# A change to a kernel

A Trainium2 kernel in raw Bass. Each change is traced through the code before it is run; then its result is given, and at the end why.

## The inputs

From the reference program:

~~~python
D_MODEL = 1024
BATCH = 1
SEQ = 256
DEPTH = 2
PLE_DIM = 256
D_FF = 2752
M_HEADS = 4
M_HEAD_DIM = 256
M_WIDTH = M_HEADS * M_HEAD_DIM
M_CHUNK = 64
CONV_K = 4
A_Q_HEADS = 16
A_KV_HEADS = 4
A_HEAD_DIM = 64
A_GROUP = A_Q_HEADS // A_KV_HEADS
A_WIDTH = A_Q_HEADS * A_HEAD_DIM
A_KV_WIDTH = A_KV_HEADS * A_HEAD_DIM
WINDOW = 128
A_BLOCK = 128
EPS = 1e-6
N_IN = 4 * M_WIDTH + 2 * M_HEADS + A_WIDTH + 2 * A_KV_WIDTH + 2 * D_MODEL
D_MIX = D_MODEL
A_DIM = D_MIX // 4
A_GROUPS = 4
A_CHUNK = 128
B_HEAD_DIM = 128
B_DIM = D_MIX // 2
B_HEADS = B_DIM // B_HEAD_DIM
B_CONV = 4
B_CHUNK = 64
C_HEAD_DIM = 64
C_DIM = D_MIX - A_DIM - B_DIM
C_HEADS = C_DIM // C_HEAD_DIM
C_CONFIGS = ((128, 1), (512, 4), (2048, 16))
C_QBLOCK = 128
ROPE_THETA = 10000.0
IN_SIZES = (A_DIM, A_DIM, 3 * B_DIM, B_DIM, B_HEADS, B_HEADS, C_DIM, C_DIM, C_DIM)
D_IN = sum(IN_SIZES)
D_FF_2 = ((8 * D_MODEL // 3 + 127) // 128) * 128
N_EXPERTS = 8
TOP_K = 2
N_DENSE = (DEPTH + 1) // 2
def setup_inputs(seed=0):
    out = dict(first_inputs(seed))
    for name, value in second_inputs(seed + 1).items():
        if name != "x":
            out[name + "_2"] = value
    return out
def setup_inputs(seed=0):
    import zlib
    import numpy as np
    out = dict(_drawn_inputs(seed))
    spreads = {}
    factors = {'ffn1_norm': 2.697,
     'm_conv_b': 8.0,
     'm_igate_b': 46.714,
     'm_out_norm': 3.387,
     'a_q_norm': 8.0,
     'a_k_norm': 6.312,
     'a_sinks': 31.293,
     'ple_norm': 4.234,
     'a_ln_g_2': 26.464,
     'a_ln_b_2': 25.271,
     'a_bs_2': 22.019,
     'b_norm_g_2': 7.558}
    for name, (base, spread) in spreads.items():
        noise = np.random.default_rng([zlib.crc32(name.encode()), seed]).standard_normal(out[name].shape)
        drawn = base * np.exp(spread * noise) if base else spread * noise
        out[name] = __import__('jax').numpy.asarray(drawn.astype(out[name].dtype))
    for name, factor in factors.items():
        out[name] = (out[name] * factor).astype(out[name].dtype)
    return out
~~~

## The kernel

This version passes the check below. Parts that the changes do not touch are left out, as marked.

~~~python
from contextlib import ExitStack, contextmanager
import numpy as np
import concourse.bass as bass
from concourse import mybir
F32 = mybir.dt.float32
F32R = mybir.dt.float32r
U32 = mybir.dt.uint32
ALU = mybir.AluOpType
ACT = mybir.ActivationFunctionType
AX = mybir.AxisListType
P = 128
T = 256
# ... lines 13 to 116 left out
        host, one, two = halves(k)
# ... lines 118 to 153 left out
for _name, _w in (("rot", 128), ("cos", 256), ("sin", 256), ("level", 7 * 128), ("causal", 128),
# ... lines 155 to 158 left out
def constants():
    a = np.arange(P)
    row, col = a[:, None], a[None, :]
    one = np.zeros((P, N_CONST), np.float32)
# ... lines 163 to 166 left out
    put(one, CONST, "blk", (row // 64 == col // 64) * 1.0)
    put(one, CONST, "swap", (row == (col + 64) % P) * 1.0)
    put(one, CONST, "iota", np.broadcast_to(np.arange(8.0), (P, 8)))
    put(one, CONST, "tri", np.where(row > col, BIG, 0.0))
    put(one, CONST, "up", np.where(col > row, -BIG, 0.0))
    put(one, CONST, "anti", np.where(col <= row, -BIG, 0.0))
# ... lines 173 to 183 left out
    for l in range(7):
        b = 1 << l
        lev.append(((row // (2 * b) == col // (2 * b)) & (col // b % 2 == 1) & (row // b % 2 == 0)) * 1.0)
    put(two, CONST2, "level", np.concatenate(lev, 1))
    put(two, CONST2, "causal", (row <= col) * 1.0)
    masks, counts = [], []
    for b, kb in ((0, 0), (1, 0), (1, 1)):
        rel = (b * P + row) - (kb * P + col)
# ... lines 192 to 205 left out
    def add(self, key, k=1):
        self.n[key] = self.get(key) + k
        return self.n[key]
# ... lines 209 to 211 left out
    def next(self, name, k=1):
        return self.at(name, self.add(("seen", name), k))
    def one(self, name):
        self.add(("made", name))
        return 1
# ... lines 217 to 232 left out
act_step dve_step act_full dve_full act_free dve_free
# ... lines 234 to 239 left out
tab_in gmlp_in gv_arg gv_std top_logits col_ready bc_ready dt_arg dt_ready ec_arg ec_ready g_ready xt_ready x_new ml_ready y_ready
# ... lines 241 to 243 left out
def build(nc, stream, experts, x_t, p_t, params, rows_w, small_w, const, const2, gmlp_w, out, layers1=LAYERS, layers2=LAYERS):
# ... lines 245 to 249 left out
    with ctx:
# ... lines 251 to 259 left out
        S = {name: ctx.enter_context(nc.semaphore(name)) for name in SEMS}
# ... lines 261 to 277 left out
        acc = ps("acc", 4)
        actb = ps("actb", 2)
        dveb = ps("dveb", 2)
# ... lines 281 to 354 left out
        col = cut(16, at=17792)
# ... lines 356 to 463 left out
        def _(pool):
# ... lines 465 to 468 left out
            for l in range(layers2):
                pool.wait_ge(S["mt_ready"], l + 1)
                for level in range(1, 7):
                    if level > 1:
                        pool.wait_ge(S["y_ready"], 12 * l + 2 * (level - 1))
                    for ch in range(2):
                        o = slice(ch * 512, (ch + 1) * 512)
                        nc.gpsimd.tensor_tensor(MLT[:, o].rearrange("p (h t) -> p h t", h=4),
                                                MT[:, o].rearrange("p (h t) -> p h t", h=4),
                                                t2("level", level * P, P).unsqueeze(1).to_broadcast([P, 4, P]),
                                                ALU.mult).then_inc(S["ml_ready"], 1)
        @block.tensor
        def _(pe):
# ... lines 482 to 489 left out
            def unit(who, freed_by):
                k = c.get(who + "_unit")
                c.add(who + "_unit")
                if (who, k % 2) in owner:
                    name, v = owner[who, k % 2]
                    pe.wait_ge(S[name], c.at(name, v))
                owner[who, k % 2] = (freed_by, c.add(("frees", freed_by)))
                return bank_of[who][:, k % 2, :]
# ... lines 498 to 636 left out
            def moe():
# ... lines 638 to 641 left out
                def gate_up(k):
                    i = k // CHUNKS
                    w = [slab(), None]
                    for b in range(BLOCKS[i]):
                        last = b == BLOCKS[i] - 1
                        if b and PACKED[i]:
                            c.add(("frees", "half_sum"))
# ... lines 649 to 841 left out
            def layer1(l):
# ... lines 843 to 926 left out
                mm(bank, c1("blk"), sqa[:, 0:512], True, True).then_inc(S["act_full"], 1)
                query_sums(unit("dve", "rq0_out"), 0).then_inc(S["rq_full"], 1)
                for i in range(M_HEADS):
# ... lines 930 to 940 left out
                    else:
# ... lines 942 to 948 left out
                        m.then_inc(S["act_full"], 1)
# ... lines 950 to 972 left out
                c.add(("frees", "sg_ready"))
# ... lines 974 to 990 left out
                for b in range(2):
                    for dh in range(2):
# ... lines 993 to 995 left out
                        m.then_inc(S["act_full" if 2 * b + dh < 3 else "slab_used"], 1)
# ... lines 997 to 999 left out
                for j in range(2):
                    row_tiles(x2v, 2 * j, j == 0, False)
                last_rows([(x2v, 4, None), (x2v, 6, None)], u3 if l + 1 < layers1 else ht3, 2)
            def scores(b, q, k, who="dve", full="dve_full"):
                n = (b + 1) * P
                for half in range(2):
                    r = slice(half * HEAD, (half + 1) * HEAD)
                    bank = unit(who, "sc_masked")
                    for j in range(2):
                        hh = 2 * j + half
                        last = mm(bank[:, j * n:(j + 1) * n], q(hh)[r, b * P:(b + 1) * P], k(hh)[r, 0:n], True, True)
                    last.then_inc(S[full], 1)
            def turn_probs(i, nk, who="act", full="act_full"):
                pe.wait_ge(S["as_p"], c.next("as_p"))
                for kb in range(nk):
                    bank = unit(who, "pt_ready")
                    sc = gain[:, (i % 2) * 1024:(i % 2) * 1024 + 4 * nk * P].rearrange("p (h k) -> p h k", h=4)
                    for hh in range(4):
                        last = pe.transpose(bank[:, hh * P:(hh + 1) * P], sc[:, hh, kb * P:(kb + 1) * P], c1("ident"))
                    last.then_inc(S[full], 1)
            def attend(i, nk, kv, v, pt, who="dve", full="dve_full"):
                pe.wait_ge(S["pt_ready"], c.next("pt_ready", nk))
                bank = unit(who, "ha_ready")
                for hh in range(4):
                    r = (hh % 2) * HEAD
                    for kb in range(nk):
                        last = mm(bank[r:r + HEAD, (hh // 2) * P:(hh // 2 + 1) * P],
                                  v[:, kb * T + kv(hh) * HEAD:kb * T + (kv(hh) + 1) * HEAD],
                                  pt[:, kb * 512 + hh * P:kb * 512 + (hh + 1) * P], kb == 0, kb == nk - 1)
                last.then_inc(S[full], 1)
            def four(bank, lhs, rhs):
                for h in range(4):
                    last = mm(bank[:, h * P:(h + 1) * P], lhs(h), rhs(h), True, True)
                return last
            def ph(t, ch, h):
                return t[:, (4 * ch + h) * P:(4 * ch + h + 1) * P]
            def at_chunk(t, tile, ch):
                return t[:, tile * T + ch * P:tile * T + (ch + 1) * P]
            def layer2(l):
                hh = lambda t, h: t[:, h * P:(h + 1) * P]
                def project_into(bank):
                    h, low = slab()
                    for m in range(2):
                        for k in range(KT):
                            a = k * WIDE + m * P
                            last = mm3(bank[:, m * T:(m + 1) * T], h[:, a:a + P], low[:, a:a + P],
                                       x2v[:, 0, k, :], x2v[:, 1, k, :], k == 0, k == KT - 1)
                    last.then_inc(S["slab_used"], 1)
                def broadcast(bank, pair, first):
                    for j in range(2):
                        m = mm(bank[:, j * T:(j + 1) * T], pick_row(4, 2 * pair + j), rows2[0:4, first:first + T], True, True)
                    return m
                def sums(bank, src):
                    for h in range(4):
                        for ch in range(2):
                            m = mm(bank[:, 4 * ch + h:4 * ch + h + 1], at_chunk(src[h // 2], h % 2, ch), ones[:, 0:1], True, True)
                    return m
                def products(src, ch):
                    bank = unit("dve", "g_ready")
                    four(bank, lambda h: at_chunk(qkvc, 4 + h, ch), lambda h: at_chunk(qkvc, src + h, ch))\
                        .then_inc(S["dve_full"], 1)
                def turned(src, ch):
                    bank = unit("dve", "rv_ready")
                    for h in range(4):
                        last = pe.transpose(bank[:, h * P:(h + 1) * P], at_chunk(qkvc, src + h, ch), c1("ident"))
                    last.then_inc(S["dve_full"], 1)
                def block_scores(b):
                    scores(b, lambda hh: cqk[:, (hh // 2) * T:(hh // 2 + 1) * T],
                           lambda hh: cqk[:, (2 + hh // 2) * T:(3 + hh // 2) * T], "att", "at_full")
                def turn_out(ch):
                    pe.wait_ge(S["ot_ready"], c.next("ot_ready"))
                    assert c.get("dve_unit") % 2 == 0
                    bank = unit("dve", "yp_ready")
                    for h in range(4):
                        m = pe.transpose(hh(bank, h), ph(OT, ch, h), c1("ident"))
                    m.then_inc(S["t_full"], 1)
                first = c.get("dve_unit")
                assert first % 2 == 0 and c.get("act_unit") % 2 == 0
                pe.wait_ge(S["x2_ready"], c.next("x2_ready", 4))
                small_weights(unit("dve", "dve_free"))
# ... lines 1080 to 1092 stand in the diff
                pe.wait_ge(S["sq_ready"], c.next("sq_ready", 2))
                sums(acc[:, 2, :], (U[:, 0:512], U[:, 512:1024])).then_inc(S["ksum_full"], 1)
                pe.wait_ge(S["qk_ready"], c.next("qk_ready", 2))
                products(4, 0)
                products(4, 1)
                project("act", "cqk_ready", x2v, tokens=True)
                pe.wait_ge(S["rk_ready"], c.next("rk_ready"))
                for ch in range(2):
                    last = pe.transpose(acc[0:4, 3, ch * P:(ch + 1) * P], rkc[:, 4 * ch:4 * ch + 4], c1("ident"))
                last.then_inc(S["rkt_full"], 1)
                pe.wait_ge(S["cqk_ready"], c.next("cqk_ready", 2))
                for j in range(2):
                    mm(acc[:, j, :], t2("rot"), cqk[:, j * 512:(j + 1) * 512], True, True).then_inc(S["rope_full"], 1)
                project("dve", "conv_done")
                pe.wait_ge(S["bk_ready"], c.next("bk_ready"))
                for pair in range(2):
                    broadcast(unit("act", "bc_ready"), pair, 2 * T).then_inc(S["act_full"], 1)
                project("dve", "conv_done")
                c.add("att_unit", c.get("att_unit") % 2)
                for ch in range(2):
                    pe.wait_ge(S["xt_ready"], c.next("xt_ready"))
                    bank = unit("act", "x_first")
                    for h in range(4):
                        last = pe.transpose(bank[:, h * P:(h + 1) * P], ph(XT, ch, h), c1("ident"))
                    last.then_inc(S["act_full"], 1)
                pe.wait_ge(S["x_first"], c.next("x_first", 2))
                for level in range(1, 7):
                    for ch in range(2):
                        pe.wait_ge(S["ml_ready"], c.next("ml_ready"))
                        bank = unit("act", "y_ready")
                        four(bank, lambda h: ph(MLT, ch, h), lambda h: ph(X, ch, h)).then_inc(S["act_full"], 1)
                    if level == 1:
                        project("act", "gelu_ready", x2v, tokens=True)
                        pe.wait_ge(S["rope_ready"], c.next("rope_ready", 2))
                        block_scores(0)
                    if level == 2:
                        project_into(acc[:, 2, :])
                        pe.wait_ge(S["sq_ready"], c.next("sq_ready", 2))
                        sums(acc[:, 3, :], qsq).then_inc(S["qsum_full"], 1)
                    if level == 3:
                        pe.wait_ge(S["qs_ready"], c.next("qs_ready"))
                        project_into(acc[:, 3, :])
                        c.add(("frees", "conv_done"), 2)
                        block_scores(1)
                    if level == 4:
                        pe.wait_ge(S["qk_ready"], c.next("qk_ready", 2))
                        products(0, 0)
                        products(0, 1)
                        project("act", "gelu_ready", x2v, tokens=True)
                    if level == 5:
                        pe.wait_ge(S["gv_ready"], c.next("gv_ready"))
                        bank = unit("dve", "ya_ready")
                        for tt in range(2):
                            for g in range(4):
                                last = mm(bank[:, tt * T + g * HEAD:tt * T + (g + 1) * HEAD],
                                          gmw[:, g * P:(g + 1) * P],
                                          gtok[:, tt * T + g * HEAD:tt * T + (g + 1) * HEAD], True, True)
                        last.then_inc(S["dve_full"], 1)
                        turn_probs(0, 1, "att", "aT_full")
                        project("act", "silz_ready", x2v, tokens=True)
                    if level == 6:
                        pe.wait_ge(S["ya_ready"], c.next("ya_ready"))
                        bank = unit("dve", "yp_ready")
                        for ft in range(2):
                            for tt in range(2):
                                last = pe.transpose(bank[:, ft * T + tt * P:ft * T + (tt + 1) * P],
                                                    utok[:, tt * T + ft * P:tt * T + (ft + 1) * P], c1("ident"))
                        last.then_inc(S["dve_full"], 1)
                        pe.wait_ge(S["qk_ready"], c.next("qk_ready", 2))
                        turned(8, 0)
                        turned(8, 1)
                        pe.wait_ge(S["cqk_ready"], c.next("cqk_ready"))
                        attend(0, 1, lambda hh: hh, cv, ptb2[0], "att", "at_full")
                        turned(4, 0)
                        turned(4, 1)
                        turn_probs(1, 2, "att", "aT_full")
                    for ch in range(2):
                        pe.wait_ge(S["y_ready"], c.next("y_ready"))
                        if level < 6:
                            bank = unit("dve", "x_new")
                            four(bank, lambda h: ph(XT, ch, h), lambda h: ph(Y, ch, h)).then_inc(S["dve_full"], 1)
                        bank = unit("dve", "x_new")
                        four(bank, lambda h: ph(Y, ch, h), lambda h: ph(XT, ch, h)).then_inc(S["dve_full"], 1)
                    if level == 6:
                        attend(1, 2, lambda hh: hh, cv, ptb2[1], "att", "at_full")
                    pe.wait_ge(S["x_new"], c.next("x_new", 4 if level < 6 else 2))
                pe.wait_ge(S["rv_ready"], c.next("rv_ready", 4))
                for ch in range(2):
                    bank = unit("dve", "u_got")
                    four(bank, lambda h: ph(XT, ch, h), lambda h: ph(RV, ch, h)).then_inc(S["dve_full"], 1)
                bank = unit("act", "wt_ready")
                four(bank, lambda h: hh(RK, h), lambda h: ph(XT, 1, h)).then_inc(S["act_full"], 1)
                project("act", "silz_ready", x2v, tokens=True)
                pe.wait_ge(S["u_got"], c.next("u_got", 2))
                bank = unit("act", "st_ready")
                four(bank, lambda h: hh(KD, h), lambda h: ph(Uc, 0, h)).then_inc(S["act_full"], 1)
                assert (c.get("dve_unit") - first) % 2 == 0
                bank = unit("dve", "ot_ready")
                four(bank, lambda h: ph(AT, 0, h), lambda h: ph(Uc, 0, h)).then_inc(S["o_full"], 1)
                pe.wait_ge(S["yp_ready"], c.next("yp_ready"))
                pe.wait_ge(S["ha_ready"], c.at("ha_ready", 2 * (l + 1)))
                row_tiles(x2mv, 2 * OUT_ORDER[0], True, False)
                pe.wait_ge(S["wt_ready"], c.next("wt_ready"))
                pe.wait_ge(S["st_ready"], c.next("st_ready"))
                bank = unit("dve", "vn_ready")
                four(bank, lambda h: hh(WT, h), lambda h: hh(St, h)).then_inc(S["dve_full"], 1)
                turn_out(0)
                row_tiles(x2mv, 2 * OUT_ORDER[1], False, False)
                pe.wait_ge(S["vn_ready"], c.next("vn_ready"))
                pe.wait_ge(S["qd_ready"], c.next("qd_ready"))
                bank = unit("dve", "ot_ready")
                for h in range(4):
                    mm(hh(bank, h), hh(QD, h), hh(St, h), True, False)
                    last = mm(hh(bank, h), ph(AT, 1, h), hh(VN, h), False, True)
                last.then_inc(S["o_full"], 1)
                w = [slab(), slab()]
                for b in range(2):
                    if b:
                        turn_out(1)
                    pe.wait_ge(S["yp_ready"], c.next("yp_ready"))
                    for j in range(2):
                        for dh in range(2):
                            for f in range(2):
                                m = by_tokens(acc[:, 2 * b + dh, :], x2mv, 2 * OUT_ORDER[2 + j] + f, b, w[j],
                                              f * D + dh * 512, 512, False, j == 1 and f == 1)
                            if j == 1 and 2 * b + dh < 3:
                                m.then_inc(S["acc_full"], 1)
                        if b:
                            m.then_inc(S["slab_used"], 1)
                c.align()
                turn_block(ht3, 0)
                if l == LAYERS - 1:
                    pe.wait_ge(S["sw_ready"], c.next("sw_ready"))
                    logits(0)
                    turn_block(ht3, 1)
                    logits(1)
                    route()
                    moe()
                else:
                    ffn(ht3, CHUNKS, ht3, 2)
                    turn_block(ht3, 1)
            def logits(t):
                pe.wait_ge(S["x2_ready"], c.next("x2_ready", 2))
                for k in range(KT):
                    o = k * EXPERTS
                    hi, lo = (x2v[:, j, k, t * P:(t + 1) * P] for j in range(2))
                    m = mm3(acc[:, 0, 8 * t:8 * t + 8], hi, lo, swh[:, o:o + EXPERTS], swl[:, o:o + EXPERTS],
                            k == 0, k == KT - 1)
                m.then_inc(S["top_logits"], 1)
            def route():
                pe.wait_ge(S["sel_ready"], c.next("sel_ready"))
                bank = unit("dve", "dve_free")
                sel = comb[:, 16:32]
                mm(bank[:, 0:8], t2("causal"), sel[:, 0:8], True, True)
                mm(bank[:, 8:16], ones[:, 0:P], sel[:, 0:8], True, False)
                mm(bank[:, 8:16], t2("causal"), sel[:, 8:16], False, True)
                mm(bank[:, 16:24], ones[:, 0:P], sel[:, 0:8], True, False)
                mm(bank[:, 16:24], ones[:, 0:P], sel[:, 8:16], False, True).then_inc(S["dve_full"], 1)
            pe.wait_ge(S["setup_done"], c.at("setup_done", 1))
            pe.wait_ge(S["setup_in"], 32)
            for l in range(layers1):
                layer1(l)
            turn_block(ht3, 1)
            if layers2:
                pe.wait_ge(S["tab_in"], 16)
            for l in range(layers2):
                c.block = 1
                layer2(l)
        @block.scalar
        def _(act):
# ... lines 1263 to 1321 left out
            def bank_in(full=None):
                k = c.get("act_unit")
                c.add("act_unit")
                if full is None:
                    act.wait_ge(S["act_full"], c.next("act_full"))
                else:
                    act.wait_ge(S["slab_used"], c.at("slab_used", full + 1))
                return actb[:, k % 2, :]
# ... lines 1330 to 1563 left out
            def layer1(l):
# ... lines 1565 to 1695 left out
                for i in range(M_HEADS):
                    n = take()
                    if i == 0:
                        s = stdbuf()
                        go(s, bank_in(), ACT.Sqrt, bias=eps[:, 0:1], scale=1.0 / HEAD).then_inc(S["std_ready"], c.one("std_ready"))
# ... lines 1701 to 1727 left out
                    else:
                        go(gcol[:, 0:16], bank_in()[:, 0:16], ACT.Copy).then_inc(S["act_free"], c.one("act_free"))
# ... lines 1730 to 1803 left out
                def projected(b):
                    for dh in range(2):
                        bank = bank_in(n if 2 * b + dh == 3 else None)
# ... lines 1807 to 1812 left out
                x_hi(1)
                projected(1)
                ahead(n + 2)
                roots(0, 2)
                if l + 1 == layers1 and layers2:
                    act.dma_start(gmw, gmlp_w[0]).then_inc(S["gmlp_in"], 16)
                if l + 1 < LAYERS:
                    load_gain()
                table(ACT.Sigmoid)
                for j in range(3):
                    slab()
                take()
                act.wait_ge(S["rinv_ready"], c.next("rinv_ready"))
                c.add(("seen", "acc_full"), 9)
            def gates_in(b):
                for dh in range(2):
                    if 2 * b + dh < 3:
                        act.wait_ge(S["acc_full"], c.next("acc_full"))
                    else:
                        act.wait_ge(S["slab_used"], c.at("slab_used", c.get("slab")))
                    go(piece(sgp.rearrange("p (b d) -> p b d", b=2), b, dh), acc[:, 2 * b + dh, :], ACT.Sigmoid,
                       scale=rinv_t[:, b:b + 1]).then_inc(S["sp_ready"], c.one("sp_ready"))
            def layer2(l):
                def take():
                    return c.slab()
                def tap(n, j, t, bank):
                    act.wait_ge(S["slab_used"], c.at("slab_used", n + 1))
                    for f in range(2):
                        last = go(cacc2[:, t * 512 + f * T:t * 512 + (f + 1) * T], bank[:, f * T:(f + 1) * T], ACT.Copy,
                                  scale=prm("conv_w_2", l, 36 + 2 * j + f))
                    last.then_inc(S["tap_ready"], c.one("tap_ready"))
                def conv_silu(j, t, sq=None):
                    act.wait_ge(S["conv_done"], c.next("conv_done"))
                    d = qkvc[:, j * 512:(j + 1) * 512]
                    go(d, cacc2[:, t * 512:(t + 1) * 512], ACT.Silu).then_inc(S["qk_ready"], c.one("qk_ready"))
                    if sq is not None:
                        act.wait_ge(S["qk_ready"], c.own("qk_ready"))
                        go(sq, d, ACT.Square).then_inc(S["sq_ready"], c.one("sq_ready"))
                def spread(part, pair, bank):
                    go(BC.rearrange("p (h w t) -> p h w t", h=4, w=2)[:, 2 * pair:2 * pair + 2, part, :],
                       bank.rearrange("p (h t) -> p h t", h=2), ACT.Copy).then_inc(S["bc_ready"], c.one("bc_ready"))
                def ys():
                    for ch in range(2):
                        go(Y[:, ch * 512:(ch + 1) * 512], bank_in(), ACT.Copy).then_inc(S["y_ready"], c.one("y_ready"))
                def exps(i):
                    nk = i + 1
                    sc = scb2[:, i * 1024:i * 1024 + 4 * nk * P].rearrange("p (h k) -> p h k", h=4)
                    st = small2[:, i * 32:(i + 1) * 32]
                    act.wait_ge(S["as_max"], c.next("as_max"))
                    for hh in range(4):
                        last = go(sc[:, hh, :], sc[:, hh, :], ACT.Exp, bias=st[:, 4 + hh:5 + hh])
                    last.then_inc(S["as_exp"], c.one("as_exp"))
                def probs(i):
                    for kb in range(i + 1):
                        act.wait_ge(S["aT_full"], c.next("aT_full"))
                        go(ptb2[i][:, kb * 512:(kb + 1) * 512], acc[:, kb, :], ACT.Copy).then_inc(S["pt_ready"], c.one("pt_ready"))
                def gate(n, j):
                    go(silz.rearrange("p (s f) -> p s f", s=2)[:, :, j * T:(j + 1) * T],
                       bank_in(n).rearrange("p (s f) -> p s f", s=2), ACT.Silu).then_inc(S["silz_ready"], c.one("silz_ready"))
                def out_squares(ch):
                    act.wait_ge(S["o_full"], c.next("o_full"))
                    go(sqo[:, ch * 512:(ch + 1) * 512], dveb[:, ch, :], ACT.Square).then_inc(S["osq_ready"], c.one("osq_ready"))
                    act.wait_ge(S["on_var"], c.next("on_var"))
                    go(osq[:, 4 * ch:4 * ch + 4], osc[:, 4 * ch:4 * ch + 4], ACT.Sqrt).then_inc(S["hn_std"], c.one("hn_std"))
                def out_hi(ch):
                    act.wait_ge(S["t_full"], c.next("t_full"))
                    go(x2mv[:, 0, 2:6, ch * P:(ch + 1) * P], dveb[:, 0, :].rearrange("p (h t) -> p h t", h=4), ACT.Copy,
                       scale=prm("b_norm_g_2", l)).then_inc(S["oth_ready"], c.one("oth_ready"))
                k0 = take()
                ahead(k0 + 2)
                act.wait_ge(S["gate_abs"], c.next("gate_abs"))
                load_small(LAYERS + l + 1)
                go(rows2[0:4, 0:T], rows2b[0:4, 0:T], ACT.Sigmoid)
                go(rows2[0:4, 3 * T:4 * T], rows2[0:4, 2 * T:3 * T], ACT.Exp, scale=-1.0).then_inc(S["act_step"], c.one("act_step"))
                act.wait_ge(S["act_step"], c.own("act_step"))
                go(rows2b[0:4, 4 * T - 1:4 * T], prm("b_a_log_2", l, rows=4), ACT.Exp)
                go(rows2b[0:4, 2 * T:3 * T], rows2[0:4, 3 * T:4 * T], ACT.Ln, bias=1.0).then_inc(S["gate_ln"], c.one("gate_ln"))
                k1 = take()
                tap(k0, 2, 0, dveb[:, 1, :])
                ahead(k1 + 2)
# ... lines 1893 to 1900 stand in the diff
                go(cqk[:, 0:512], bank_in(cq), ACT.Copy).then_inc(S["cqk_ready"], c.one("cqk_ready"))
                act.wait_ge(S["bc_full"], c.next("bc_full"))
                spread(1, 1, dveb[:, 1, :])
                ahead(ck + 2)
                v = take()
                act.wait_ge(S["ksum_full"], c.next("ksum_full"))
                go(rkc, acc[:, 2, 0:8], ACT.Sqrt, bias=eps[:, 0:1]).then_inc(S["rq_std"], c.one("rq_std"))
                go(cqk[:, 512:1024], bank_in(ck), ACT.Copy).then_inc(S["cqk_ready"], c.one("cqk_ready"))
                act.wait_ge(S["dt_arg"], c.next("dt_arg"))
                go(DT, DT, ACT.Exp).then_inc(S["dt_ready"], c.one("dt_ready"))
                act.wait_ge(S["ec_arg"], c.next("ec_arg"))
                go(sm2[:, 8:16], sm2[:, 0:8], ACT.Exp).then_inc(S["ec_ready"], c.one("ec_ready"))
                ahead(v + 2)
                q0 = take()
                go(cv, bank_in(v), ACT.Copy).then_inc(S["cqk_ready"], c.one("cqk_ready"))
                ahead(q0 + 2)
                q1 = take()
                spread(0, 0, bank_in())
                spread(0, 1, bank_in())
                tap(q0, 0, 0, dveb[:, 0, :])
                ahead(q1 + 2)
                tap(q1, 1, 1, dveb[:, 1, :])
                for ch in range(2):
                    go(X[:, ch * 512:(ch + 1) * 512], bank_in(), ACT.Copy).then_inc(S["x_first"], c.one("x_first"))
                n = None
                for level in range(1, 7):
                    ys()
                    if level < 6:
                        n = take()
                        ahead(n + 2)
                    if level == 1:
                        conv_silu(0, 0, qsq[0])
                        conv_silu(1, 1, qsq[1])
                        go(gtok, bank_in(n), ACT.Gelu_apprx_tanh).then_inc(S["gelu_ready"], c.one("gelu_ready"))
                    if level == 2:
                        act.wait_ge(S["gv_arg"], c.next("gv_arg"))
                        go(small2[:, 28:30].unsqueeze(2), small2[:, 24:28].rearrange("p (s m) -> p s m", s=2)[:, :, 1:2],
                           ACT.Sqrt, bias=eps[:, 1:2]).then_inc(S["gv_std"], c.one("gv_std"))
                        tap(n, 4, 0, acc[:, 2, :])
                    if level == 3:
                        exps(0)
                        conv_silu(4, 0)
                        tap(n, 5, 1, acc[:, 3, :])
                        if l == LAYERS - 1:
                            split_small()
                    if level == 4:
                        exps(1)
                        conv_silu(5, 1)
                        go(utok, bank_in(n), ACT.Gelu_apprx_tanh).then_inc(S["gelu_ready"], c.one("gelu_ready"))
                    if level == 5:
                        probs(0)
                        gate(n, 0)
                    if level == 6:
                        probs(1)
                        go(QD.rearrange("p (h t) -> p h t", h=4), BC.rearrange("p (h w t) -> p h w t", h=4, w=2)[:, :, 1, P:T],
                           ACT.Exp).then_inc(S["qd_exp"], c.one("qd_exp"))
                        load_gain()
                        load_gain()
                n = take()
                ahead(n + 2)
                go(WT, bank_in(), ACT.Copy).then_inc(S["wt_ready"], c.one("wt_ready"))
                gate(n, 1)
                go(St, bank_in(), ACT.Copy).then_inc(S["st_ready"], c.one("st_ready"))
                n = take()
                out_squares(0)
                ahead(n + 2)
                n = take()
                out_hi(0)
                ahead(n + 2)
                if l + 1 < layers2:
                    act.wait_ge(S["ya_ready"], c.at("ya_ready", l + 1))
                    act.dma_start(gmw, gmlp_w[l + 1]).then_inc(S["gmlp_in"], 16)
                n = take()
                out_squares(1)
                ahead(n + 2)
                take()
                out_hi(1)
                c.align()
                deviations(early=True)
                if l == LAYERS - 1:
# ... lines 1981 to 2008 left out
        def _(dve):
# ... lines 2010 to 2034 left out
            def bank_in(full=None):
                k = c.get("dve_unit")
                c.add("dve_unit")
                if full is None:
                    dve.wait_ge(S["dve_full"], c.next("dve_full"))
                else:
                    dve.wait_ge(S["slab_used"], c.at("slab_used", full + 1))
                return dveb[:, k % 2, :]
# ... lines 2043 to 2433 left out
            def layer1(l):
# ... lines 2435 to 2528 left out
                b = bank_in()
# ... lines 2530 to 2595 left out
                for j in range(4):
                    if j:
                        n = take()
                    b = bank_in(n)
# ... lines 2600 to 2604 left out
                for j in range(4):
                    b = bank_in(slab())
# ... lines 2607 to 2642 left out
            def scores_masked(i, b, mask, banks=None):
                nk = b + 1
                sc = gain[:, (i % 2) * 1024:(i % 2) * 1024 + 4 * nk * P].rearrange("p (h k) -> p h k", h=4)
                for half in range(2):
                    if banks is not None:
                        dve.wait_ge(S["at_full"], c.next("at_full"))
                    bb = (bank_in() if banks is None else banks[:, half, :])[:, 0:2 * nk * P].rearrange("p (h k) -> p h k", h=2)
# ... lines 2650 to 2681 left out
            def heads_out(dst, tile, b, bank=None):
                if bank is not None:
                    dve.wait_ge(S["at_full"], c.next("at_full"))
                bb = (bank_in() if bank is None else bank)[:, 0:2 * P].rearrange("p (k t) -> p k t", k=2)
# ... lines 2686 to 2691 left out
            def layer2(l):
                b = bank_in()
# ... lines 2694 to 2719 left out
                colv = lambda ch, part: col[:, (2 * ch + part) * 4:(2 * ch + part + 1) * 4]
                def decayed(dst, ch, done):
                    b = bank_in()
# ... lines 2723 to 2743 left out
                dve.wait_ge(S["col_ready"], c.next("col_ready"))
                dve.wait_ge(S["bc_ready"], c.next("bc_ready", 2))
# ... lines 2746 to 2783 left out
                dve.wait_ge(S["bc_ready"], c.next("bc_ready", 2))
# ... lines 2785 to 2788 left out
                for ch in range(2):
                    last = TT(g4(c8(X, ch)), g4(c8(MT, ch)), bc4(t2("level", 0, P)), ALU.mult)
# ... lines 2791 to 2797 left out
                for level in range(1, 7):
                    if level < 6:
                        n = take()
                    if level == 2:
                        dve.wait_ge(S["gelu_ready"], c.next("gelu_ready"))
                        norm_gmlp(l)
                    if level == 3:
# ... lines 2805 to 2808 left out
                    if level == 4:
# ... lines 2810 to 2813 left out
                    if level == 5:
                        dve.wait_ge(S["gelu_ready"], c.next("gelu_ready"))
                        u2 = utok.rearrange("p (s g d) -> p s g d", s=2, g=4)
                        b2 = bank_in().rearrange("p (s g d) -> p s g d", s=2, g=4)
# ... lines 2818 to 2823 left out
                    if level == 6:
                        split((x2mv[:, 0, 0:2, :], x2mv[:, 1, 0:2, :]),
                              bank_in().rearrange("p (k t) -> p k t", k=2), "yp_ready")
                        for ch in range(2):
                            TT(g4(c8(RV, ch)), g4(bank_in()), each4(colv(ch, 0)), ALU.mult).then_inc(S["rv_ready"], c.one("rv_ready"))
                        heads_out(x2mv, 6, 0, acc[:, 1, :])
                        TT(g4(KD), g4(bank_in()), each4(sm2[:, 8:12]), ALU.mult).then_inc(S["rv_ready"], c.one("rv_ready"))
                        TT(g4(RK), g4(bank_in()), each4(sm2[:, 16:20]), ALU.mult).then_inc(S["rv_ready"], c.one("rv_ready"))
                    if level > 1:
                        dve.wait_ge(S["x_new"], c.own("x_new"))
                    for ch in range(2):
                        if level < 6:
                            TT(c8(X, ch), c8(X, ch), bank_in(), ALU.subtract).then_inc(S["x_new"], c.one("x_new"))
                        TT(c8(XT, ch), c8(XT, ch), bank_in(), ALU.subtract).then_inc(S["x_new"], c.one("x_new"))
                    if level == 2:
                        scores_in(0, 0, t2("dmask", 0, P), None, acc)
                    if level == 3:
# ... lines 2841 to 2843 left out
                    if level < 6:
# ... lines 2845 to 2848 left out
                for ch in range(2):
                    V.tensor_copy(c8(Uc, ch), bank_in()).then_inc(S["u_got"], c.one("u_got"))
# ... lines 2851 to 2876 left out
                TT(VN, c8(Uc, 1), bank_in(), ALU.subtract).then_inc(S["vn_ready"], c.one("vn_ready"))
# ... lines 2878 to 2920 left out
            def route():
# ... lines 2922 to 2968 left out
                b = bank_in()
# ... lines 2970 to 2988 left out
                spread = rt[:, 256:512].rearrange("p (s a b) -> p s a b", s=4, a=8)
                for q in range(4):
                    last = TT(spread[:, q], inner(comb[:, 8 * q:8 * q + 8]), of8(wh_is), ALU.mult)
                last.then_inc(S["dve_step"], c.one("dve_step"))
                dve.wait_ge(S["dve_step"], c.own("dve_step"))
                V.tensor_reduce(perm.rearrange("p (s a) -> p s a", s=4), spread, AX.X, ALU.add).then_inc(S["dve_step"], c.one("dve_step"))
# ... lines 2995 to 3018 left out
def _launch(inputs, layers1, layers2, bacc, run):
# ... lines 3020 to 3022 left out
    for n, (name, at, kind, first) in enumerate(plan):
# ... lines 3024 to 3032 left out
        else:
            piece = w[first:first + 2 * P]
            for f in range(2):
                part = piece[f * P:(f + 1) * P]
                stream[n, :part.shape[0], f * D:(f + 1) * D] = part
# ... lines 3038 to 3092 left out
~~~

## The check

Each version is built for the chip and then run in the instruction-level simulator with its race detector on. The run must end, and the outputs must be finite and agree with the reference within bounds. A version can fail by a data race, a semaphore race, a deadlock, NaN or inf, wrong values, a read of memory that it has not written, or a refusal by the build. The simulator fills memory that was never written with NaN and refuses most reads of bytes that still belong to an earlier tile.

## Change 1, to the kernel above

~~~diff
--- before.py
+++ after.py
@@ -1080,13 +1080,12 @@
                 project("dve", "conv_done")
                 project("dve", "conv_done")
                 pe.wait_ge(S["rows_ready"], c.next("rows_ready"))
-                bank = unit("act", "col_ready")
                 for ch in range(2):
                     for part in range(2):
-                        last = pe.transpose(bank[:, (2 * ch + part) * 4:(2 * ch + part + 1) * 4],
+                        last = pe.transpose(acc[:, 0, (2 * ch + part) * 4:(2 * ch + part + 1) * 4],
                                             rows2[0:4, part * T + ch * P:part * T + (ch + 1) * P], c1("ident", 4, 0, 4))
                 last.then_inc(S["act_full"], 1)
-                broadcast(unit("act", "bc_ready"), 0, T).then_inc(S["act_full"], 1)
+                broadcast(acc[:, 1, :], 0, T).then_inc(S["act_full"], 1)
                 project("act", "cqk_ready")
                 broadcast(unit("dve", "bc_ready"), 1, T).then_inc(S["bc_full"], 1)
                 project("act", "cqk_ready")
@@ -1893,8 +1892,10 @@
                 cq = take()
                 tap(k1, 3, 1, dveb[:, 0, :])
                 conv_silu(2, 0, U[:, 0:512])
-                go(col, bank_in()[:, 0:16], ACT.Copy).then_inc(S["col_ready"], c.one("col_ready"))
-                spread(1, 0, bank_in())
+                act.wait_ge(S["act_full"], c.next("act_full"))
+                go(col, acc[:, 0, 0:16], ACT.Copy).then_inc(S["col_ready"], c.one("col_ready"))
+                act.wait_ge(S["act_full"], c.next("act_full"))
+                spread(1, 0, acc[:, 1, :])
                 ahead(cq + 2)
                 ck = take()
                 conv_silu(3, 1, U[:, 512:1024])
~~~

### Trace

1. The diff, hunk by hunk.
- PE hunk, first part: `bank = unit("act", "col_ready")` is removed. The four column transposes write `acc[:, 0, 0:16]` instead of an `actb` bank.
- PE hunk, second part: the first `broadcast` writes `acc[:, 1, :]` instead of `unit("act", "bc_ready")`. Both `act_full` increments stay.
- ScalarE hunk: two `bank_in()` calls become explicit `act_full` waits, with reads of `acc[:, 0, 0:16]` and `acc[:, 1, :]`.

2. Counts. `bank_in()` without an argument does `act.wait_ge(S["act_full"], c.next("act_full"))`. The new lines wait the same two times, so the values are unchanged. `act_unit` loses two on both engines and keeps its parity; `assert ... c.get("act_unit") % 2 == 0` still holds in layer l=1.

3. Operands. PE writes fp32 PSUM and ScalarE reads PSUM, both legal. Each read follows the `act_full` increment attached to the last PE write of its bank, and matmuls complete in program order (the Trainium skill, "PSUM — Partial Sum Buffer"). Bank 0 is read while bank 1 is written, which are different banks. No unwritten bytes are read: columns 0:16 come from four transposes of four columns, and bank 1 gets 2 × 256 columns.

4. What leaves with the `unit` calls. `unit` records `owner[who, k % 2] = (freed_by, c.add(("frees", freed_by)))`, and the next user of that bank waits `c.at(name, v)`. Two things go: the waits on the previous owners of `actb`, and one count each of `("frees", "col_ready")` and `("frees", "bc_ready")` per layer.

5. Previous owners of `actb`. The two `project("act", "cqk_ready")` calls now take k%2 = 0 and 1 and inherit those owner waits through `unit`. The body of `project` is left out. On the printed lines those banks stay guarded.

6. The `bc_ready` count. ScalarE still increments it four times in l=0: `spread(1, 0)` gives 1, `spread(1, 1, dveb[:, 1, :])` gives 2, `spread(0, 0)` gives 3, `spread(0, 1)` gives 4. Before the change PE recorded frees 1, 2, 3, 4 in that order. Now `unit("dve", "bc_ready")` records 1, and the two `unit("act", "bc_ready")` record 2 and 3. No `c.add(("frees", "bc_ready"))` compensates, although the kernel does this elsewhere, as in `c.add(("frees", "conv_done"), 2)`. Every recorded value is one too low in l=0 and two too low in l=1. The body of `at` is left out.

7. Does the low value expose `dveb[:, 1, :]`? Dve units from `first`: small weights bank 0, projections banks 1 and 0, broadcast bank 1, `products(4, 0)` bank 0, `products(4, 1)` bank 1. The last waits `bc_ready` ≥ 1, which `spread(1, 0)` already meets, while the reader of that bank is `spread(1, 1)`. The other PE waits before it are `sq_ready` 2 and `qk_ready` 2. Both are raised by `conv_silu(3, 1, U[:, 512:1024])`, which ScalarE runs before `spread(1, 1)`. The owner wait of `products(4, 0)` is `conv_done` of the second projection, also earlier.

8. Could the unseen `project` close it? Its second `cqk_ready` call waits for a slab. `ahead(cq + 2)` precedes `spread(1, 1)` and `ahead(ck + 2)` follows it, so slab ck was loaded earlier. No printed wait orders ScalarE's read of `dveb[:, 1, :]` before the matmul writes of `products(4, 1)`. A write-after-read race on one PSUM bank, already in l=0. The value 1 is reached by a single ScalarE increment, so the wait itself is unambiguous; the fault shows as a data race.

9. The act banks. After the two `project("act", "cqk_ready")` units, `project(..., tokens=True)` takes `actb` 0, the pair broadcasts take banks 1 and 0 with recorded 2 and 3. The `x_first` transposes then take bank 1 waiting `bc_ready` ≥ 2 (3 needed) and bank 0 waiting ≥ 3 (4 needed). They also wait `xt_ready`, and VectorE has `dve.wait_ge(S["bc_ready"], c.next("bc_ready", 2))` a second time, reaching 4; where `xt_ready` is raised is left out. This is later than step 8 in any case.

10. Reuse of `acc` 0 and 1. The rope matmuls overwrite them after `pe.wait_ge(S["cqk_ready"], c.next("cqk_ready", 2))`. Those increments come from ScalarE copies queued after `go(col, ...)` and `spread(1, 0, ...)` on its FIFO queue, which orders the reads first.

11. Earlier readers of `acc` 0 and 1, from the previous layer's tail, lie partly in lines left out. PE passes `x2_ready` 4 and `rows_ready` before the new writes; whether these cover every reader cannot be shown.

12. Weighing. No wait grows, so deadlock is unlikely, and nothing points to a build refusal. The certain fault is the shifted `bc_ready` count: `products(4, 1)` writes `dveb[:, 1, :]` with no order against `spread(1, 1)`, on every schedule. Steps 9 and 11 are possible races, one later and one earlier, of the same kind. The run is expected to stop on a data race.

Verdict before the run: it fails with a data race (chance of passing: 6 in 100).

### Result

The version failed with a data race.

~~~text
PsumBankConflict: PSUM bank conflict (core 0): PE WRITE(dveb) and the earlier Activation READ(dveb) both use PSUM bank 7, partitions 0-31, and nothing orders them: the earlier instruction is Activation instruction #801 and engine PE is only synchronized with Activation instructions through #799.
Prior Instruction I-21770 : ACT Activation wait:S[bc_full]>=1 out=[dt.float32@mix_set+7808:[[17936, 128], [512, 2], [1, 256]]] in=[dt.float32@dveb_set+512:[[1024, 128], [1, 512]], 0, 1, 0] func=ActivationFunctionType.Copy  update:S[bc_ready]++1
Current Instruction I-11446 :  PE Matmult wait:S[bc_ready]>=1 out=[dt.float32@dveb_set+512:[[1024, 128], [1, 128]]] in=[dt.float32@mix_set+4608:[[17936, 128], [1, 128]], dt.float32@mix_set+4608:[[17936, 128], [1, 128]]] start_tensor_calc=True stop_tensor_calc=True tile_size=(128, 128) tile_position=(0, 0) 
~~~

## Trying a fix

Steps 6 to 8 found it: Matmult I-11446 of `products(4, 1)` waits `bc_ready` >= 1, so `spread(1, 1, dveb[:, 1, :])`, I-21770, stays unordered. The removed `unit("act", "bc_ready")` must leave its frees count behind; no printed `unit` names `col_ready` any more.

~~~diff
--- before.py
+++ after.py
@@ -1086,4 +1086,5 @@
                                             rows2[0:4, part * T + ch * P:part * T + (ch + 1) * P], c1("ident", 4, 0, 4))
                 last.then_inc(S["act_full"], 1)
+                c.add(("frees", "bc_ready"))
                 broadcast(acc[:, 1, :], 0, T).then_inc(S["act_full"], 1)
                 project("act", "cqk_ready")
~~~

The added count makes the recorded values 2, 3 and 4 in l=0 again, and four higher in l=1. `products(4, 1)` then waits for `spread(1, 1)`, and the `x_first` transposes for 3 and 4, which closes step 9 too. ScalarE reaches 2 without needing those products, so a deadlock is unlikely. What remains is step 11: earlier readers of `acc` 0 and 1 before l=1, which `x2_ready` and `rows_ready` likely cover. Chance of passing: 88 in 100.

The patched version passed the check.

The run confirms the added `bc_ready` count and the forecast; the patched version was not run on a chip. The patch cures the fault and keeps the whole change, giving up only an overlap of `products(4, 1)` with `spread(1, 1)` that was never safe. The lost `col_ready` count stays lost: no printed `unit` uses it, but adding it back would keep the books right for a later user.

## Why change 1 failed

The deciding rule comes from the code of `unit`: where a later `unit` waits for the recorded `frees` value and nothing else orders the bank's next writer after its last reader, that value must be at least the semaphore's value after the increment of the bank's last reader, and a value that PE can wait for without deadlock, so the count must then include increments whose bank `unit` did not hand out. Before the change the removed call counted that earlier increment. A chip would be harmed where the two overlap (not run): the Trainium skill, "PSUM — Partial Sum Buffer", states that two engines on one bank and quadrant at once raise a collision error.

The trace in hindsight. The forecast before the first run was right: steps 6 to 8 decided it, and they hold. Step 6 left the unprinted `at` open; the printed wait confirms its value. Step 8 rested on the left-out `project` and on `ahead`, whose body is not printed; the message shows that they give no order. The low waits of step 9 vanish in the patched version, which records 3 and 4. That version keeps the writes to `acc` 0 and 1, so its pass closes the doubt of step 11 for the simulator.

To carry over. When a change moves a release counter and the increments of its semaphore out of step, for instance by removing a call to a bank-allocation helper while the consumer still increments, recount every later wait on that semaphore and match each value to the instruction that reads the bank.
